# A change to a kernel

A Trainium2 kernel in raw Bass. Each change is traced through the code before it is run; then its result is given, and at the end why.

## The inputs

From the reference program:

~~~python
D_MODEL = 1024
BATCH = 1
SEQ = 256
DEPTH = 2
HEAD_DIM = 64
N_HEADS_A = 4
N_HEADS_B = 4
N_HEADS_C = 4
N_HEADS_D = 4
N_KV_D = 2
DIFF_DIM = HEAD_DIM // 2
IDX_HEADS = 8
IDX_DIM = 64
TOPK_MAX = 256
WINDOW = 128
BLOCK = 128
D_FF = 4 * D_MODEL
D_PLE = 256
ROPE_THETA = 10000.0
EPS = 1e-6
NEG_INF = -1e30
MIX_WIDTH = (N_HEADS_A + N_HEADS_B + N_HEADS_C + N_HEADS_D) * HEAD_DIM
SPLIT_WIDTHS = (
    N_HEADS_A * HEAD_DIM, N_HEADS_A * HEAD_DIM, N_HEADS_A * HEAD_DIM,
    IDX_HEADS * IDX_DIM, IDX_DIM, IDX_HEADS,
    N_HEADS_B * HEAD_DIM, N_HEADS_B * HEAD_DIM, N_HEADS_B * HEAD_DIM,
    N_HEADS_B,
    N_HEADS_C * HEAD_DIM, N_HEADS_C * HEAD_DIM, N_HEADS_C * HEAD_DIM,
    N_HEADS_D * HEAD_DIM, N_KV_D * HEAD_DIM, N_KV_D * HEAD_DIM,
)
D_IN = sum(SPLIT_WIDTHS)
D_MIX = D_MODEL
A_DIM = D_MIX // 4
A_GROUPS = 4
A_CHUNK = 128
B_HEAD_DIM = 128
B_DIM = D_MIX // 2
B_HEADS = B_DIM // B_HEAD_DIM
B_CONV = 4
B_CHUNK = 64
C_HEAD_DIM = 64
C_QBLOCK = 128
def setup_inputs(seed=0):
    out = dict(first_inputs(seed))
    for name, value in second_inputs(seed + 1).items():
        if name != "x":
            out[name + "_2"] = value
    return out
def setup_inputs(seed=0):
    import zlib
    import numpy as np
    out = dict(_drawn_inputs(seed))
    spreads = {}
    factors = {'lambda_q2': 3.304,
     'a_ln_g_2': 25.028,
     'a_ln_b_2': 28.665,
     'a_bs_2': 7.547,
     'b_norm_g_2': 14.982}
    for name, (base, spread) in spreads.items():
        noise = np.random.default_rng([zlib.crc32(name.encode()), seed]).standard_normal(out[name].shape)
        drawn = base * np.exp(spread * noise) if base else spread * noise
        out[name] = __import__('jax').numpy.asarray(drawn.astype(out[name].dtype))
    for name, factor in factors.items():
        out[name] = (out[name] * factor).astype(out[name].dtype)
    return out
~~~

## The kernel

This version passes the check below. Parts that the changes do not touch are left out, as marked.

~~~python
import math
from contextlib import ExitStack
import numpy as np
import concourse.bass as bass
from concourse import mybir
F32 = mybir.dt.float32
F32R = mybir.dt.float32r
I32 = mybir.dt.int32
U32 = mybir.dt.uint32
ALU = mybir.AluOpType
ACT = mybir.ActivationFunctionType
AX_X = mybir.AxisListType.X
P = 128
D = 1024
S = 256
NTB = S // P
KT = D // P
DEPTH = 2
# ... lines 19 to 21 left out
HD = 64
# ... lines 23 to 25 left out
A_Q, A_K, A_V, A_IQ, A_IK, A_IW = 0, 256, 512, 768, 1280, 1344
B_Q, B_K, B_V, B_F = 1352, 1608, 1864, 2120
C_Q, C_K, C_V = 2124, 2380, 2636
D_Q, D_K, D_V, D_IN = 2892, 3148, 3276, 3404
IDX_HEADS = 8
D_IN2 = 3336
H2 = 4
DK = 128
# ... lines 34 to 40 left out
N_TAPS = DEPTH * 4 * 12
ALPHA = (2.0 * DEPTH) ** 0.25
R = 5
H = 4
LEAD = 4
SLOT = 2048
HALF = FF2 // 2
# ... lines 48 to 74 left out
    for tb in range(NTB):
# ... lines 76 to 99 left out
        self.sem, self.made, self.seen = sem, 0, {}
    def next(self, who, n=1):
        self.seen[who] = self.seen.get(who, 0) + n
        return self.seen[who]
def build(nc, at, n_const, const_d, w, out_d):
# ... lines 105 to 123 left out
    xTh = sb("xTh", [P, KT, S], F32R)
# ... lines 125 to 128 left out
    VEC = sb("VEC", [P, 2, D])
# ... lines 130 to 132 left out
    AT_ = sb("AT_", [P, 8, P])
# ... lines 134 to 136 left out
    COLS = sb("COLS", [P, N_TAPS + 8])
# ... lines 138 to 141 left out
    G = ctx.enter_context(nc.psum_tensor("G", [P, 6, 512], F32))
    T = [G[:, 4 + i, :] for i in range(2)]
    Sp = ctx.enter_context(nc.psum_tensor("Sp", [P, 2, 512], F32))
    def c(name):
        o, n = at[name]
        return C[:, o:o + n]
    ident = c("ident")
# ... lines 149 to 154 left out
    p_bf, p_sink = small(8), small(8)
# ... lines 156 to 165 left out
    nsink = small(4)
# ... lines 167 to 170 left out
    iws, cums = small(16).rearrange("p (t h) -> p t h", t=2), small(8).rearrange("p (t h) -> p t h", t=2)
# ... lines 172 to 178 left out
    PROJ = ar(0, NTB * D_IN).rearrange("p (t n) -> p t n", t=NTB)
    o = NTB * D_IN
    QKT = ar(o, 21 * S).rearrange("p (b s) -> p b s", b=21)
# ... lines 182 to 184 left out
    ROPE_A = ar(o, 1024)
    ROPE_B = ar(o + 1024, 1024)
# ... lines 187 to 189 left out
    IDR = parts_at("IDR", arena_base, o, [P, P])
    MKC = parts_at("MKC", arena_base, o + 128, [P, 2 * P])
    MKS = parts_at("MKS", arena_base, o + 384, [P, 2 * P])
    NUP = ar(o + 640, 256)
# ... lines 194 to 201 left out
    IKD = AT_[:, 0:6, :].rearrange("p (q t) n -> p q t n", q=3)
    LF = sb("LF", [P, NTB, 4])
    GL = sb("GL", [P, NTB, 4])
    BETA = sb("BETA", [P, NTB, 4])
    ROT = sb("ROT", [P, 384])
    RCOS = ROT[:, 0:128].rearrange("p (t n) -> p t n", t=2)
    RSIN = ROT[:, 128:256].rearrange("p (t n) -> p t n", t=2)
    RCOS32 = ROT[:, 256:320].rearrange("p (t n) -> p t n", t=2)
    RSIN32 = ROT[:, 320:384].rearrange("p (t n) -> p t n", t=2)
# ... lines 211 to 282 left out
    c_loaded = [sig("first_tables_loaded"), sig("tables_loaded")]
# ... lines 284 to 291 left out
    w_used = sig("w_used")
# ... lines 293 to 296 left out
    g_dve, g_act = sig("g_taken_dve"), sig("g_taken_act")
    t_full = [sig("t_full0"), sig("t_full1")]
    t_taken = [sig("t_taken0"), sig("t_taken1")]
# ... lines 300 to 304 left out
    a2d, d2a = sig("act_to_dve"), sig("dve_to_act")
    d2p, p2d = sig("dve_to_pool"), sig("pool_to_dve")
    d2pe = sig("dve_to_pe")
# ... lines 308 to 317 left out
    c_rotated = sig("differential_heads_rotated")
    d_rotated = sig("sliding_heads_rotated")
    in_half = sig("last_columns_first_block")
# ... lines 321 to 333 left out
    n_use = {"pe": 0, "dve": 0, "act": 0}
    g_dve_in = [[], []]
    vec_free = []
    block = ctx.enter_context(nc.Block())
    def step(eng, ins, s):
# ... lines 339 to 344 stand in the diff
    def uses_rows(W, per=2):
        v = W.rearrange("(k p) n -> p k n", p=P)
        n = v.shape[1]
        return [[(v[:, k:k + per], None, per)] for k in range(0, n, per)]
    def uses_pair(Wg, Wu, ch):
# ... lines 350 to 356 stand in the diff
    whole_dve = []
# ... lines 358 to 365 stand in the diff
        whole_dve += range(len(TILES), len(TILES) + LEAD)
        for n0 in range(0, D_FF, 512):
            TILES += uses_cols(w["w_mlp_up"][l], n0, n0 + 512)
        TILES += uses_rows(w["w_mlp_down"][l])
        whole_dve += range(len(TILES), len(TILES) + 1 + LEAD)
        TILES += uses_rows(w["w_ple_proj"][l]) + uses_rows(w["w_ple_gate"][l])
# ... lines 372 to 393 left out
    def _(sp):
# ... lines 395 to 411 left out
        sp.dma_start(C[:, 0:c1], const_d[:, 0:c1]).then_inc(c_loaded[0].sem, 16)
        sp.dma_start(POS[:, :], w["positions"][0].rearrange("(t p) -> p t", p=P), allow_slow_non_contiguous=True).then_inc(pos_loaded.sem, 16)
        for tb in range(NTB):
            sp.dma_start(X[:, tb, :], w["x"][0, tb * P:(tb + 1) * P, :]).then_inc(x_loaded[tb].sem, 16)
        for n, use in enumerate(TILES):
            if n == R:
                small_parameters()
                sp.dma_start(C[:, c1:], const_d[:, c1:]).then_inc(c_loaded[1].sem, 16)
            if n >= R:
                sp.wait_ge(w_used.sem, n - R + 1)
            width = sum(x[2] for x in use)
# ... lines 423 to 428 left out
        def expert(i, e):
            ds = bass.ds(e, 1)
            for j in range(UNITS_E):
                u, c0 = j % KT, HALF * (j // (2 * KT) % 2)
                sp.wait_ge(w_used.sem, i * UNITS_E + (U0 + j - KT + 1))
# ... lines 434 to 439 left out
        sp.wait_ge(w_used.sem, U0)
# ... lines 441 to 447 left out
        for tb in range(NTB):
# ... lines 449 to 464 left out
    SCALE = {"a": HD ** -0.5, "b": HD ** -0.5, "c": 32 ** -0.5, "d": HD ** -0.5}
# ... lines 466 to 471 left out
    O_COL = {"a": 0, "b": 256, "c": 512, "d": 768, "e": 768}
    QK_COLS = [A_Q, A_Q + 128, A_K, A_K + 128, A_IQ, A_IQ + 128, A_IQ + 256, A_IQ + 384, ("twice", A_IK),
               B_Q, B_Q + 128, B_K, B_K + 128, C_Q, C_Q + 128, C_K, C_K + 128, D_Q, D_Q + 128, ("twice", D_K), ("twice", D_K + 64)]
# ... lines 475 to 484 stand in the diff
    N_ROWS = 16 * 2
    @block.tensor
    def _(pe):
# ... lines 488 to 501 left out
        def banks_free(banks):
# ... lines 503 to 505 left out
            if a:
                pe.wait_ge(g_act.sem, a)
# ... lines 508 to 512 left out
        def bank_free_t(i):
            if t_free[i]:
                pe.wait_ge(t_free[i][0].sem, t_free[i][1])
# ... lines 516 to 531 left out
        def cols_tile(slots, j, tb, width, bank, groups=range(4)):
# ... lines 533 to 538 left out
        def rows_tile(slots, m, ah, al, k0, n, tb, out, groups=range(4)):
# ... lines 540 to 549 left out
        def lead(src, ready, part, banks_of, slots_per_half, tail, after_first=None):
# ... lines 551 to 581 left out
        def first_cols(src, ready, widths, by, times=1):
# ... lines 583 to 610 left out
        def product_rows(ah, al, n_tiles, by, behind, tail):
            banks_free(range(4))
            for t in range(n_tiles - LEAD):
# ... lines 614 to 616 left out
                last.then_inc(w_used.sem, 1)
# ... lines 618 to 621 left out
            for tb in range(NTB):
                for j in range(LEAD):
# ... lines 624 to 630 left out
                    if tb:
                        last.then_inc(w_used.sem, 1)
# ... lines 633 to 635 left out
        def product_tokens(src, ready, by, tail, after_first=None):
# ... lines 637 to 639 left out
        pe.wait_ge(c_loaded[0].sem, 16)
        for l in range(DEPTH):
            def xn_block(tb):
                pe.wait_ge(xn_ready.sem, xn_ready.next("pe"))
            def x_block(tb):
                pe.wait_ge(d2pe.sem, d2pe.next("pe"))
# ... lines 646 to 649 left out
            def head_source(q, tb):
                col = QK_COLS[q]
# ... lines 652 to 654 left out
            def head_transposes(i, first, n):
                transposes(i, [(T[i][:, k * S + tb * P:k * S + tb * P + P], head_source(first + k, tb)) for k in range(n) for tb in range(NTB)],
                           act_takes=i == 0)
# ... lines 658 to 660 left out
            def index_dots(r):
                tb, h0, n = DOTS[r]
                if r:
                    pe.wait_ge(idx_taken.sem, len(DOTS) * l + r)
                for h in range(h0, h0 + n):
                    p0 = 64 * (h % 2)
                    last = pe.matmul(dot_map(sp2, tb, h), QKT[p0:p0 + 64, 4 + h // 2, tb * P:(tb + 1) * P], QKT[p0:p0 + 64, 8, 0:P * (tb + 1)],
                                     start=True, stop=True)
                last.then_inc(idx_s.sem, 1)
            for i in range(2, 5):
                b = 2 * (i % 2)
                banks_free([b, b + 1])
                for j in range(2):
                    slots = weights()
                    for tb in range(NTB):
                        last = cols_tile(slots, j, tb, 512, b + tb)
                    last.then_inc(w_used.sem, 1)
# ... lines 678 to 702 stand in the diff
                bh, bl = slot_cols_of(ring_hi, last_cols[j][0], width), slot_cols_of(ring_lo, last_cols[j][1], width)
                toks = slice(tb * P, (tb + 1) * P)
                for k in range(4):
                    kk = 4 * (j % 2) + k
                    last = product(bank[:, 0:width], xTh[:, kk, toks], xTl[:, kk, toks], bh[:, k, :], bl[:, k, :], kk == 0, kk == KT - 1)
                if tb:
                    last.then_inc(w_used.sem, 1)
                elif j % 2:
                    last.then_inc(in_half.sem, 1)
            for j in range(LEAD):
                last_cols.append(weights())
# ... lines 714 to 721 stand in the diff
                kind, j, tb = UNITS[u]
                nk = P * (tb + 1)
                out = g_map(u, nk)
                if kind == "a":
                    pe.wait_ge(mask_made.sem, NTB * l + tb + 1)
                if kind == "b" and tb == 0:
                    pe.wait_ge(d2pe.sem, d2pe.next("pe"))
# ... lines 729 to 887 left out
        for l in range(DEPTH):
            first_chunk(X, x_block, IN2_CHUNKS[0][1] - IN2_CHUNKS[0][0], ("act",))
            ones = c("upper1")[:, P:2 * P]
            for q, i in enumerate(SEQ2):
                n0, n1 = IN2_CHUNKS[i]
# ... lines 893 to 1064 left out
        for tb in range(NTB):
# ... lines 1066 to 1078 left out
        last = pe.matmul(Sp[:, 1, 16:24], ones, ANY[:, 1, :], start=False, stop=True)
# ... lines 1080 to 1157 left out
        for tb in range(NTB):
# ... lines 1159 to 1165 left out
    def _(act):
# ... lines 1167 to 1179 left out
        def met(n, ahead=H - 1):
            n_use["act"] += n
            high_parts(n_use["act"] + ahead)
        def full(n, ahead=H - 1):
            met(n, ahead)
            act.wait_ge(w_used.sem, n_use["act"])
# ... lines 1186 to 1188 left out
        def evac(dst):
            t1()
            n = dst.free_size()
            nc.scalar.activation(dst, T[1][:, 0:n].rearrange("p (k s) -> p k s", k=dst.shape[1]), ACT.Copy).then_inc(t_taken[1].sem, 1)
        def high_evac(i, dst):
            n_x[i] += 1
            act.wait_ge(x_full[i].sem, n_x[i])
            nc.scalar.activation(dst, T[i][:, :].rearrange("p (k s) -> p k s", k=dst.shape[1]), ACT.Copy).then_inc(x_hi[i].sem, 1)
        def high_evac_half(dst):
            high_evac(0, dst)
# ... lines 1199 to 1204 left out
        def mean_square(src, tb):
            nc.scalar.activation(XN[:, tb, :], src, ACT.Square, scale=D ** -0.5, accum_out=ssq[:, tb:tb + 1]).then_inc(s_ssq.sem, 1)
        def block_sum(tb):
            if tb == 0:
                act.wait_ge(g_half.sem, g_half.next("act"))
            else:
                act.wait_ge(w_used.sem, n_use["act"])
        def mean_square_of_product(tb, src=G):
            block_sum(tb)
            mean_square(src[:, 2 * tb:2 * tb + 2, :].rearrange("p b n -> p (b n)"), tb)
        def mean_square_of_x(tb):
            act.wait_ge(d2a.sem, d2a.next("act"))
            mean_square(X[:, tb, :], tb)
        def normed_in(n, of_product):
            met(n, 0)
            for tb in range(NTB):
                of_product(tb)
                met(0, 1 + 2 * tb)
                mean_square_of_x(tb)
                met(0, 2 + 2 * tb)
                block_evac(tb)
        def heads_evac(dst):
            act.wait_ge(p_full.sem, p_full.next("act"))
            n = dst.free_size()
            nc.scalar.activation(dst, T[0][:, 0:n].rearrange("p (k s) -> p k s", k=dst.shape[1]), ACT.Copy).then_inc(p_taken.sem, 1)
# ... lines 1230 to 1239 left out
        for l in range(DEPTH):
            if l == 0:
# ... lines 1242 to 1247 left out
                act.wait_ge(d2a.sem, d2a.next("act"))
                nc.scalar.activation(SN[:, :, :], KK_[:, :, :], ACT.Sin)
                nc.scalar.activation(SH[:, :, :], KK_[:, :, :], ACT.Sin, scale=0.5).then_inc(a2d.sem, 1)
# ... lines 1251 to 1268 stand in the diff
                    act.wait_ge(d2a.sem, d2a.next("act"))
# ... lines 1270 to 1299 stand in the diff
            heads_evac(QKT[:, QK_D:QK_D + 4, 0:P])
            act.wait_ge(w_used.sem, n_use["act"] + 2)
            columns_taken(5, 1, Sp[:, 0, :])
            for u in range(NU):
                for kb in range(UNITS[u][2] + 1):
                    heads_evac(PT[:, kb, :, :])
                if u == 5:
                    high_evac_half(xTh[:, 0:4, 0:P])
                if u == 9:
                    high_evac_half(xTh[:, 4:8, P:2 * P])
                if u + 2 < NU:
                    exps(u + 2)
                if u == 1:
                    act.wait_ge(w_used.sem, n_use["act"] + 3)
                    columns_taken(6, 1, Sp[:, 1, :])
                if u == 2:
                    heads_evac(QKT[:, QK_C:QK_C + 4, P:2 * P])
# ... lines 1317 to 1326 stand in the diff
                    b = 2 * (ch % 2)
                    nc.scalar.activation(HB[:, ch % 2, :, :], G[:, b:b + 2, :], ACT.Relu).then_inc(g_act.sem, 1)
                if ch:
# ... lines 1330 to 1340 left out
            nc.scalar.activation(PLR[:, 0, :], Sp[:, :, :].rearrange("p b n -> p (b n)"), ACT.Copy).then_inc(a2pe.sem, 1)
            met(1, 3)
            act.wait_ge(w_used.sem, n_use["act"])
            nc.scalar.activation(PLR[:, 1, :], Sp[:, :, :].rearrange("p b n -> p (b n)"), ACT.Copy).then_inc(a2d.sem, 1)
            met(0, 4)
            block_evac(1)
            def gate(tb):
                block_sum(tb)
                nc.scalar.activation(XN[:, tb, :], G[:, 2 * tb:2 * tb + 2, :].rearrange("p b n -> p (b n)"), ACT.Sigmoid).then_inc(g_act.sem, 1)
# ... lines 1350 to 1358 left out
        for l in range(DEPTH):
            block_evac(1)
            def norms(o_, between=None):
# ... lines 1362 to 1366 left out
                nc.scalar.activation(sq, sq, ACT.Exp, scale=-0.5).then_inc(a2d.sem, 1)
            def conv_silu(g):
                act.wait_ge(d2a.sem, d2a.next("act"))
# ... lines 1370 to 1380 left out
            for q, i in enumerate(SEQ2):
                n0, n1 = IN2_CHUNKS[i]
                b = 2 * (q % 2)
                full(2, H - 1 if q < len(SEQ2) - 1 else 0)
                if i in (0, 4):
# ... lines 1386 to 1388 left out
                    last.then_inc(g_act.sem, 1)
                elif i <= 3:
                    nc.scalar.activation(PAD[:, 4 * (i - 1) + 2:4 * i, 3:], G[:, b + 1, :].rearrange("p (m s) -> p m s", m=2), ACT.Copy).then_inc(g_act.sem, 1)
                else:
                    o_ = BA2 + (n0 - 2560)
                    nc.scalar.activation(P2[:, 1, o_:o_ + n1 - n0], G[:, b + 1, 0:n1 - n0], ACT.Copy).then_inc(g_act.sem, 1)
# ... lines 1395 to 1448 left out
            for tb in range(NTB):
                act.wait_ge(o_full.sem, o_full.next("act"))
                for h in range(H2):
                    last = nc.scalar.activation(SQ[:, (4 * tb + h) * P:(4 * tb + h + 1) * P], Sp[:, tb, h * P:(h + 1) * P], ACT.Square,
                                                scale=DK ** -0.5, accum_out=ms8[:, 4 * tb + h:4 * tb + h + 1])
# ... lines 1454 to 1533 left out
    def _(dve):
# ... lines 1535 to 1537 left out
        def do(ins, s=None):
            step(dve, ins, s or dstep)
        def low_parts(upto):
            while n_lo[0] < min(upto, U0):
# ... lines 1542 to 1545 left out
                v.tensor_tensor(ring_lo[:, n % R, cs], ring[:, n % R, cs], ring_hi[:, n % H, cs].bitcast(F32), ALU.subtract).then_inc(w_lo.sem, 1)
        def met(n, ahead=H - 1):
            n_use["dve"] += n
            low_parts(n_use["dve"] + ahead)
        def full(n, ahead=H - 1):
            met(n, ahead)
            dve.wait_ge(w_used.sem, n_use["dve"])
        def low_evac(i, dst, high):
            n_x[i] += 1
            dve.wait_ge(x_hi[i].sem, n_x[i])
            v.tensor_tensor(dst, T[i][:, :].rearrange("p (k s) -> p k s", k=dst.shape[1]), high.bitcast(F32), ALU.subtract).then_inc(x_taken[i].sem, 1)
        def block_sum(tb):
            if tb == 0:
                dve.wait_ge(g_half.sem, g_half.next("dve"))
            else:
                dve.wait_ge(w_used.sem, n_use["dve"])
        def t0():
            n_t[0] += 1
            dve.wait_ge(t_full[0].sem, n_t[0])
        def evac(dst):
            t0()
            n = dst.free_size()
            do(v.tensor_copy(dst, T[0][:, 0:n].rearrange("p (k s) -> p k s", k=dst.shape[1])), t_taken[0])
# ... lines 1569 to 1575 left out
        def rope(x, cos, sin, heads, width, ra, rb):
            xv = x.rearrange("p (h d) -> p h d", h=heads)
            n = heads * width
            a, b = ra[:, 0:n].rearrange("p (h d) -> p h d", h=heads), rb[:, 0:n].rearrange("p (h d) -> p h d", h=heads)
            hw = width // 2
            do(v.tensor_tensor(a, xv, cos.unsqueeze(1).to_broadcast([P, heads, width]), ALU.mult))
            do(v.tensor_tensor(b[:, :, 0:hw], xv[:, :, hw:], sin[:, 0:hw].unsqueeze(1).to_broadcast([P, heads, hw]), ALU.mult))
            do(v.tensor_tensor(b[:, :, hw:], xv[:, :, 0:hw], sin[:, hw:].unsqueeze(1).to_broadcast([P, heads, hw]), ALU.mult))
            return v.tensor_tensor(xv, a, b, ALU.add)
# ... lines 1585 to 1587 left out
        def g_tokens(tb, src=G):
            return src[:, 2 * tb:2 * tb + 2, :].rearrange("p b n -> p (b n)")
        def normed_product(tb, gain, src=G):
            dve.wait_ge(s_rstd.sem, s_rstd.next("dve"))
            do(v.scalar_tensor_tensor(XN[:, tb, :], g_tokens(tb, src), rstd[:, tb:tb + 1], gain, ALU.mult, ALU.mult), g_dve)
        def added_to_x(tb, s):
            if s is d2pe:
                by_halves(lambda cs: v.tensor_tensor(X[:, tb, cs], X[:, tb, cs], XN[:, tb, cs], ALU.add), s)
            else:
                do(v.tensor_tensor(X[:, tb, :], X[:, tb, :], XN[:, tb, :], ALU.add), s)
# ... lines 1598 to 1609 stand in the diff
                block_evac(tb)
        dve.wait_ge(c_loaded[0].sem, 16)
        def angles():
            dve.wait_ge(pos_loaded.sem, 16)
# ... lines 1614 to 1622 left out
        def rotations():
            dve.wait_ge(a2d.sem, a2d.next("dve"))
# ... lines 1625 to 1631 left out
        def lambda_sums():
            dve.wait_ge(loaded.sem, N_LOADED)
            for q in range(2):
                do(v.tensor_tensor(p_lam[:, 2 * q], p_lam[:, 2 * q], p_lam[:, 2 * q + 1], ALU.mult))
            do(v.tensor_reduce(lamt[:, 0:2], p_lam[:, 0], AX_X, ALU.add))
            do(v.tensor_reduce(lamt[:, 2:4], p_lam[:, 2], AX_X, ALU.add), d2a)
        def parameters():
            dve.wait_ge(a2d.sem, a2d.next("dve"))
            do(v.tensor_tensor(RWl[:, :, :], RW[:, :, :], RWh[:, :, :].bitcast(F32), ALU.subtract))
            do(v.tensor_tensor(lamt[:, 0:2], lamt[:, 2:4], lamt[:, 0:2], ALU.subtract))
            for l in range(DEPTH):
                lam0 = 0.8 - 0.6 * math.exp(-0.3 * l)
                do(v.tensor_scalar(lamt[:, l:l + 1], lamt[:, l:l + 1], lam0, None, ALU.subtract))
                do(v.tensor_scalar(p_sub[:, l, :], p_sub[:, l, :], 1.0 - lam0, None, ALU.mult))
            do(v.tensor_scalar(p_sink, p_sink, -1.0, None, ALU.mult))
        for l in range(DEPTH):
            lsl = slice(4 * l, 4 * l + 4)
            if l == 0:
                angles()
                for tb in range(NTB):
                    pre_norm(tb, VEC[:, 1, :])
                low_parts(1)
                block_evac(0)
                low_parts(2)
# ... lines 1656 to 1665 stand in the diff
                dve.wait_ge(idx_taken.sem, len(DOTS) * l + r + 1)
                for h in range(h0, h0 + n):
                    d = dot_map(DOT_R, tb, h)
                    if h == 0:
# ... lines 1670 to 1701 stand in the diff
                nm = c("nm")[:, 2 * P - nk:2 * P]
                if first == 0:
                    do(v.tensor_tensor(sc, sc, nm, ALU.subtract))
                for _ in range(first, last):
                    do(v.max(top8, sc))
                    do(v.match_replace(sc, top8, sc, TAKEN))
# ... lines 1708 to 1713 stand in the diff
                dve.wait_ge(scores.sem, scores.next("dve"))
                do(v.tensor_reduce(nmx[:, li, :], g_map(u, P * (tb + 1)), AX_X, ALU.max, negate=True))
                if kind == "d":
                    do(v.scalar_tensor_tensor(nmx[:, li, :], nmx[:, li, :], SCALE[kind], nsink, ALU.mult, ALU.min))
                    do(v.tensor_tensor(esk[:, li, :], nmx[:, li, :], nsink, ALU.subtract), maxed)
# ... lines 1719 to 1730 left out
            def out(u):
                kind, j, tb = UNITS[u]
                li = u % 2
                n = 2 if kind == "c" else 4
                dve.wait_ge(pv_done.sem, pv_done.next("dve"))
                o0 = O_COL[kind] + 128 * j
                dst = XN[:, tb, o0:o0 + 64 * n].rearrange("p (m d) -> p m d", m=n)
                src = T[1][:, 0:256].rearrange("p (m d) -> p m d", m=4)
                weights_ = rinv[:, li, :].unsqueeze(2).to_broadcast([P, 4, 64])
                if kind == "c":
                    both = AT_[:, 6:8, :].rearrange("p b (m d) -> p (b m) d", m=2)
                    do(v.tensor_tensor(both, src, weights_, ALU.mult))
                    do(v.tensor_tensor(dst, both[:, 0:2, :], both[:, 2:4, :], ALU.add), o_ready)
                else:
                    do(v.tensor_tensor(dst, src, weights_, ALU.mult), o_ready)
            def sublayer_squares(tb):
                oc = XN[:, tb, 512:768]
                cs = slice(4 * tb, 4 * tb + 4)
                do(v.tensor_tensor(SQC, oc, oc, ALU.mult))
                do(v.tensor_reduce(ms8[:, cs], SQC.rearrange("p (h n) -> p h n", h=4), AX_X, ALU.add))
                do(v.tensor_scalar(ms8[:, cs], ms8[:, cs], 1.0 / HD, EPS, ALU.mult, ALU.add), d2p)
            def sublayer_norm(tb):
                dve.wait_ge(p2d.sem, p2d.next("dve"))
                oh = XN[:, tb, 512:768].rearrange("p (h d) -> p h d", h=4)
                do(v.tensor_tensor(oh, oh, r8[:, 4 * tb:4 * tb + 4].unsqueeze(2).to_broadcast([P, 4, 64]), ALU.mult))
                do(v.tensor_tensor(oh, oh, p_sub[:, l, :].unsqueeze(1).to_broadcast([P, 4, 64]), ALU.mult), cd_ready)
            def low_evac_half(half, tb):
# ... lines 1758 to 1780 stand in the diff
            for u in range(NU):
                if u + 2 < NU:
# ... lines 1783 to 1794 stand in the diff
                    dve.wait_ge(g_act.sem, l * G_ACT + 2 * IN_N + ch + 1)
                    do(v.tensor_tensor(HB[:, ch % 2, :, :], HB[:, ch % 2, :, :], HB[:, ch % 2, :, :], ALU.mult), hb_ready)
                if ch:
# ... lines 1798 to 1813 left out
            def gated_embedding(tb):
                if tb == 0:
                    dve.wait_ge(a2d.sem, a2d.next("dve"))
                dve.wait_ge(g_act.sem, l * G_ACT + 2 * IN_N + 8 + 1 + tb)
# ... lines 1818 to 1858 left out
        for l in range(DEPTH):
            lsl = slice(4 * l, 4 * l + 4)
# ... lines 1861 to 1864 left out
            def dilated_masked(u):
                nk = P * (u + 1)
                nm = c(f"nm_dil{u}").unsqueeze(1)
# ... lines 1868 to 1904 left out
            for q, i in enumerate(SEQ2):
                n0, n1 = IN2_CHUNKS[i]
# ... lines 1907 to 1926 left out
                    do(v.tensor_tensor(WST, T[0][:, :].rearrange("p (g t) -> p g t", g=4), c("upper1")[:, 0:P].unsqueeze(1).to_broadcast([P, 4, P]), ALU.mult),
                       t_taken[0])
# ... lines 1929 to 2061 left out
        for tb in range(NTB):
# ... lines 2063 to 2065 left out
        for tb in range(NTB):
# ... lines 2067 to 2095 left out
        for tb in range(NTB):
# ... lines 2097 to 2151 left out
        for tb in range(NTB):
# ... lines 2153 to 2156 left out
    def _(pool):
        g = nc.gpsimd
        def load(dst, src, s=loaded):
# ... lines 2160 to 2180 left out
        def asked(dst, src, n, s_in=d2p, s_out=p2d):
# ... lines 2182 to 2184 left out
        def met(n, ahead=H - 1):
            n_lo[1] += n
            while n_lo[0] < min(n_lo[1] + ahead, U0):
                t = n_lo[0]
                n_lo[0] += 1
                if t in whole_dve:
                    continue
                cs = slice(of_dve(t), floats_of(TILES[t]))
                pool.wait_ge(w_hi.sem, t + 1)
                g.tensor_tensor(ring_lo[:, t % R, cs], ring[:, t % R, cs], ring_hi[:, t % H, cs].bitcast(F32), ALU.subtract).then_inc(w_lo_pool.sem, 1)
        def rope(x, cos, sin, heads, width, a, b, s=None):
            xv = x.rearrange("p (h d) -> p h d", h=heads)
            a, b = a.rearrange("p (h d) -> p h d", h=heads), b.rearrange("p (h d) -> p h d", h=heads)
            hw = width // 2
            step(pool, g.tensor_tensor(a, xv, cos.unsqueeze(1).to_broadcast([P, heads, width]), ALU.mult), pstep)
            step(pool, g.tensor_tensor(b[:, :, 0:hw], xv[:, :, hw:], sin[:, 0:hw].unsqueeze(1).to_broadcast([P, heads, hw]), ALU.mult), pstep)
            step(pool, g.tensor_tensor(b[:, :, hw:], xv[:, :, 0:hw], sin[:, hw:].unsqueeze(1).to_broadcast([P, heads, hw]), ALU.mult), pstep)
            step(pool, g.tensor_tensor(xv, a, b, ALU.add), s or pstep)
        def gains(q, name, l):
            vec_loaded[q].made += 16
            pool.dma_start(VEC[:, q, :], w[name][l].partition_broadcast(P)).then_inc(vec_loaded[q].sem, 16)
# ... lines 2206 to 2208 left out
        pool.wait_ge(c_loaded[0].sem, 16)
# ... lines 2210 to 2213 left out
        for l in range(DEPTH):
# ... lines 2215 to 2220 left out
            def rotated(col, heads, width, tb, s=None):
                cos, sin = (RCOS32, RSIN32) if width == 32 else (RCOS, RSIN)
                n = heads * width
                rope(PROJ[:, tb, col:col + n], cos[:, tb, :], sin[:, tb, :], heads, width, XN[:, 1, 0:n], XN[:, 1, 256:256 + n], s)
            def sliding(tb):
                rotated(D_Q, 4, 64, tb)
                rotated(D_K, 2, 64, tb)
                for q, col in enumerate((D_K, D_K + 64)):
# ... lines 2229 to 2244 stand in the diff
                asked(r8[:, 4 * tb:4 * tb + 4], ms8[:, 4 * tb:4 * tb + 4], 4)
            for q in range(2):
                gains_loaded(q)
# ... lines 2248 to 2259 left out
        for l in range(DEPTH):
            if l:
                pool.wait_ge(d2pe.sem, vec_free[2 * l - 1])
# ... lines 2263 to 2275 left out
            pool.wait_ge(g_act.sem, DEPTH * G_ACT + (l + 1) * len(IN2_CHUNKS))
# ... lines 2277 to 2293 left out
            pool.wait_ge(d2pe.sem, vec_free[2 * l])
# ... lines 2295 to 2325 left out
~~~

## The check

Each version is built for the chip and then run in the instruction-level simulator with its race detector on. The run must end, and the outputs must be finite and agree with the reference within bounds. A version can fail by a data race, a semaphore race, a deadlock, NaN or inf, wrong values, a read of memory that it has not written, or a refusal by the build. The simulator fills memory that was never written with NaN and refuses most reads of bytes that still belong to an earlier tile. The race detector takes semaphore waits and drains, with what follows from them, as order. Queue order serves between TensorE's matmuls and transposes, except in the row-tile case below; on another engine it does not order a compute instruction's write after an earlier compute instruction's read, whatever the distance. It also counts as data races, when nothing orders them, two engines on one PSUM bank and 32-partition quadrant, reads included; two matmuls from different row tiles of one tiling mode into one bank and quadrant; and two Pool instructions in which different Q7 cores both read or both write the same 16 partitions, the cores being counted from each operand's start partition. A wait on an engine's compute instruction covers its earlier compute instructions. Most reads of SBUF or PSUM bytes last written under another tensor's name are refused, padding included.

## Change 1, to the kernel above

~~~diff
--- before.py
+++ after.py
@@ -339,6 +339,14 @@
         ins.then_inc(s.sem, 1)
         s.made += 1
         eng.wait_ge(s.sem, s.made)
+    def uses_pieces(W, pieces):
+        uses, c0 = [[], []], 0
+        for n0, n1 in pieces:
+            v = W[:, n0:n1].rearrange("(j k p) n -> j p k n", j=2, p=P)
+            for j in range(2):
+                uses[j].append((v[j], c0, n1 - n0))
+            c0 += n1 - n0
+        return uses
     def uses_cols(W, n0, n1):
         v = W[:, n0:n1].rearrange("(j k p) n -> j p k n", j=2, p=P)
         return [[(v[j], 0, n1 - n0)] for j in range(2)]
@@ -350,7 +358,9 @@
         g = Wg[:, ch * CH2:(ch + 1) * CH2].rearrange("(j k p) n -> j p k n", j=2, p=P)
         u = Wu[:, ch * CH2:(ch + 1) * CH2].rearrange("(j k p) n -> j p k n", j=2, p=P)
         return [[(g[j], 0, CH2), (u[j], CH2, CH2)] for j in range(2)]
-    IN_CHUNKS = [(n, min(n + 512, D_IN)) for n in range(0, D_IN, 512)]
+    IN_CHUNKS = [[(A_IQ, A_IK)], [(A_IK, A_IK + 512)], [(A_Q, A_V)], [(A_IK + 512, A_IK + 1024)], [(A_IK + 1024, A_IK + 1536)],
+                 [(A_IK + 1536, A_IK + 2048)], [(A_V, A_IQ), (A_IK + 2048, D_IN)]]
+    assert sorted(x for ch in IN_CHUNKS for x in ch) == [(0, 512), (512, 768), (768, 1280), (1280, 1792), (1792, 2304), (2304, 2816), (2816, 3328), (3328, D_IN)]
     IN2_CHUNKS = [(0, 512), (512, 1024), (1024, 1536), (1536, 2048), (2048, 2560), (2560, 3072), (3072, D_IN2)]
     SEQ2 = [0, 1, 2, 3, 5, 6, 4]
     TILES = []
@@ -358,8 +368,8 @@
     for l in range(DEPTH):
         if l:
             whole_dve += range(len(TILES), len(TILES) + LEAD)
-        for n0, n1 in IN_CHUNKS:
-            TILES += uses_cols(w["w_in"][l], n0, n1)
+        for pieces in IN_CHUNKS:
+            TILES += uses_pieces(w["w_in"][l], pieces)
         whole_dve += range(len(TILES), len(TILES) + LEAD)
         rows = uses_rows(w["w_out"][l])
         TILES += rows[2:] + rows[:2]
@@ -475,10 +485,13 @@
     def g_map(u, nk):
         h = G[:, 2 * (u % 2):2 * (u % 2) + 2, :].rearrange("p b (m s) -> p (b m) s", m=2)
         return h[:, :, 0:nk]
-    QK_A = [(0, 2), (2, 2), (4, 2), (6, 2), (8, 1)]
+    QK_A = [(0, 2), (2, 2)]
+    QK_I = [(4, 2), (6, 2), (8, 1)]
     QK_B = [(9, 2), (11, 2)]
     QK_C, QK_D = 13, 17
     N_CHOOSE = TOPK // 8
+    LOW_AT = (1, 2, 4, 6)
+    CHOOSE_AT = (0, 3, 4, 5)
     IN_N = len(IN_CHUNKS)
     G_ACT = 2 * IN_N + 8 + NTB
     N_LOADED = 16 * 13
@@ -678,25 +691,29 @@
                     if (i, j) == (2, 1) and l == 0:
                         pe.wait_ge(rows_loaded.sem, N_ROWS)
                         transposes(0, [(T[0][:, 0:N_TAPS], TAPS), (T[0][:, N_TAPS:N_TAPS + 8], ABS)])
+                    if (i, j) == (2, 1):
+                        pe.wait_ge(d2pe.sem, d2pe.next("pe"))
+                        head_transposes(0, *QK_I[0])
+                        head_transposes(1, *QK_I[1])
                     if (i, j) == (3, 0):
+                        pe.wait_ge(d2pe.sem, d2pe.next("pe"))
+                        head_transposes(0, *QK_I[2])
+                        head_transposes(1, *QK_B[0])
+                    if (i, j) == (3, 1):
+                        bank_free_t(0)
+                        index_dots(0)
+                    if (i, j) == (4, 0):
+                        pe.wait_ge(d2pe.sem, d2pe.next("pe"))
                         head_transposes(0, *QK_A[0])
                         head_transposes(1, *QK_A[1])
-                    if (i, j) == (3, 1):
-                        pe.wait_ge(d2pe.sem, d2pe.next("pe"))
-                        head_transposes(0, *QK_A[2])
-                        head_transposes(1, *QK_A[3])
-                    if (i, j) == (4, 0):
-                        head_transposes(0, *QK_A[4])
-                        head_transposes(1, *QK_B[0])
+                        index_dots(1)
                     if (i, j) == (4, 1):
-                        bank_free_t(0)
-                        bank_free_t(1)
-                        index_dots(0)
                         head_transposes(0, *QK_B[1])
+                        index_dots(2)
                 for tb in range(NTB):
                     chunk_made([b + tb], ("act",))
             last_cols = []
-            widths = [n1 - n0 for n0, n1 in IN_CHUNKS[5:]]
+            widths = [sum(n1 - n0 for n0, n1 in pieces) for pieces in IN_CHUNKS[5:]]
             def last_columns(j, tb):
                 bank = Sp[:, j // 2, :] if tb else G[:, 2 - 2 * (j // 2), :]
                 width = widths[j // 2]
@@ -714,8 +731,6 @@
                 if j % 2 == 0:
                     banks_free([2 - j])
                 last_columns(j, 0)
-                if j < 2:
-                    index_dots(1 + j)
                 if j % 2:
                     chunk_made([3 - j], ("act",))
             def logits(u):
@@ -1251,18 +1266,33 @@
                 high_parts(LEAD)
                 block_evac(1)
             def columns_taken(i, tb, src):
-                n0, n1 = IN_CHUNKS[i]
-                nc.scalar.activation(PROJ[:, tb, n0:n1], src[:, 0:n1 - n0], ACT.Copy).then_inc(g_act.sem, 1)
+                c0 = 0
+                for n0, n1 in IN_CHUNKS[i]:
+                    last = nc.scalar.activation(PROJ[:, tb, n0:n1], src[:, c0:c0 + n1 - n0], ACT.Copy)
+                    c0 += n1 - n0
+                last.then_inc(g_act.sem, 1)
             def dots_taken(r):
                 act.wait_ge(idx_s.sem, idx_s.next("act"))
                 if r:
                     act.wait_ge(d2a.sem, d2a.next("act"))
                 nc.scalar.activation(DOT_R, Sp[:, :, :].rearrange("p b n -> p (b n)"), ACT.Relu).then_inc(idx_taken.sem, 1)
+            def tables():
+                if l == 0:
+                    act.wait_ge(c_loaded[1].sem, 16)
+                nc.scalar.activation(IDR[:, :], ident, ACT.Copy)
+                nc.scalar.activation(MKC[:, :], c("nm"), ACT.Copy, scale=-1.0)
+                nc.scalar.activation(MKS[:, :], c("nm_slide"), ACT.Copy, scale=-1.0)
+                nc.scalar.activation(NUP, c("upper1"), ACT.Copy, scale=-1.0 / SCALE["b"])
             for i in range(5):
+                full(1)
+                if i == 3:
+                    heads_evac(QKT[:, 8:9, :])
+                    evac(QKT[:, 9:11, :])
                 if i == 4:
-                    heads_evac(QKT[:, 4:6, :])
-                    evac(QKT[:, 6:8, :])
-                full(2)
+                    heads_evac(QKT[:, 0:2, :])
+                    evac(QKT[:, 2:4, :])
+                    dots_taken(1)
+                full(1)
                 for tb in range(NTB):
                     columns_taken(i, tb, G[:, 2 * (i % 2) + tb, :])
                 if i == 2 and l == 0:
@@ -1270,30 +1300,22 @@
                     nc.scalar.activation(RWh[:, :, :], RW[:, :, :], ACT.Copy)
                     nc.scalar.activation(lamt, lamt, ACT.Exp).then_inc(a2d.sem, 1)
                 if i == 2:
-                    heads_evac(QKT[:, 0:2, :])
-                    evac(QKT[:, 2:4, :])
+                    heads_evac(QKT[:, 4:6, :])
+                    evac(QKT[:, 6:8, :])
                 if i == 3:
-                    if l == 0:
-                        act.wait_ge(c_loaded[1].sem, 16)
-                    nc.scalar.activation(IDR[:, :], ident, ACT.Copy)
-                    nc.scalar.activation(MKC[:, :], c("nm"), ACT.Copy, scale=-1.0)
-                    nc.scalar.activation(MKS[:, :], c("nm_slide"), ACT.Copy, scale=-1.0)
-                    nc.scalar.activation(NUP, c("upper1"), ACT.Copy, scale=-1.0 / SCALE["b"])
-            heads_evac(QKT[:, 8:9, :])
-            evac(QKT[:, 9:11, :])
-            dots_taken(0)
+                    dots_taken(0)
+                    tables()
             heads_evac(QKT[:, 11:13, :])
             met(0, LEAD)
-            dots_taken(1)
-            act.wait_ge(in_half.sem, 2 * l + 1)
-            columns_taken(5, 0, G[:, 2, :])
             dots_taken(2)
-            act.wait_ge(in_half.sem, 2 * l + 2)
-            columns_taken(6, 0, G[:, 0, :])
             act.wait_ge(d2a.sem, d2a.next("act"))
             step(act, nc.scalar.activation(GL[:, :, :], GL[:, :, :], ACT.Abs), astep)
             step(act, nc.scalar.activation(GL[:, :, :], GL[:, :, :], ACT.Exp, scale=-1.0), astep)
             nc.scalar.activation(GL[:, :, :], GL[:, :, :], ACT.Ln, bias=c("one")).then_inc(a2d.sem, 1)
+            act.wait_ge(in_half.sem, 2 * l + 1)
+            columns_taken(5, 0, G[:, 2, :])
+            act.wait_ge(in_half.sem, 2 * l + 2)
+            columns_taken(6, 0, G[:, 0, :])
             heads_evac(QKT[:, QK_C:QK_C + 4, 0:P])
             exps(0)
             exps(1)
@@ -1317,10 +1339,13 @@
                 if u == 3:
                     heads_evac(QKT[:, QK_D:QK_D + 4, P:2 * P])
                     high_evac_half(xTh[:, 4:8, 0:P])
-                if u < 4:
+                if u in LOW_AT:
                     met(1, LEAD)
-            high_evac_half(xTh[:, 0:4, P:2 * P])
-            normed_in(4, lambda tb: mean_square_of_product(tb, G if tb else Sp))
+            def mixed(tb):
+                mean_square_of_product(tb, G if tb else Sp)
+                if tb == 0:
+                    high_evac_half(xTh[:, 0:4, P:2 * P])
+            normed_in(4, mixed)
             for ch in range(9):
                 if ch < 8:
                     full(2)
@@ -1598,12 +1623,14 @@
         def pre_norm(tb, gain):
             dve.wait_ge(s_rstd.sem, s_rstd.next("dve"))
             by_halves(lambda cs: v.scalar_tensor_tensor(XN[:, tb, cs], X[:, tb, cs], rstd[:, tb:tb + 1], gain[:, cs], ALU.mult, ALU.mult), xn_ready)
-        def normed_in(n, addend, gain):
+        def normed_in(n, addend, gain, beside=None):
             met(n, 0)
             g_half.next("dve")
             for tb in range(NTB):
                 addend(tb)
                 added_to_x(tb, d2a)
+                if beside and tb == 0:
+                    beside()
                 met(0, 1 + 2 * tb)
                 pre_norm(tb, gain)
                 met(0, 2 + 2 * tb)
@@ -1656,10 +1683,9 @@
                 rotations()
                 low_parts(LEAD)
                 block_evac(1)
-            def rotate(col, heads, width):
-                cos, sin = (RCOS32, RSIN32) if width == 32 else (RCOS, RSIN)
+            def rotate(col, heads, s=None):
                 for tb in range(NTB):
-                    do(rope(PROJ[:, tb, col:col + heads * width], cos[:, tb, :], sin[:, tb, :], heads, width, ROPE_A, ROPE_B))
+                    do(rope(PROJ[:, tb, col:col + heads * 64], RCOS[:, tb, :], RSIN[:, tb, :], heads, 64, ROPE_A, ROPE_B), s if tb else None)
             def add_dots(r, s=None):
                 tb, h0, n = DOTS[r]
                 sc = NMA[:, tb, 0:P * (tb + 1)]
@@ -1670,32 +1696,6 @@
                         do(v.tensor_scalar(sc, d, iws[:, tb, 0:1], None, ALU.mult))
                     else:
                         do(v.scalar_tensor_tensor(sc, d, iws[:, tb, h:h + 1], sc, ALU.mult, ALU.add), s if h == h0 + n - 1 else None)
-            for i in range(5):
-                met(2)
-                dve.wait_ge(g_act.sem, l * G_ACT + 2 * (i + 1))
-                if i == 0:
-                    rotate(A_Q, 8, 64)
-                if i == 1 and l == 0:
-                    lambda_sums()
-                if i == 2 and l == 0:
-                    t0()
-                    do(v.tensor_copy(COLS[:, :], T[0][:, 0:N_TAPS + 8]), t_taken[0])
-                if i == 3 and l == 0:
-                    parameters()
-                    dve.wait_ge(c_loaded[1].sem, 16)
-                if i == 2:
-                    rotate(A_IQ, 9, 64)
-                    do(v.tensor_scalar(iws, PROJ[:, :, A_IW:A_IW + 8], IDX_HEADS ** -0.5 * HD ** -0.5, None, ALU.mult))
-                    for tb in range(NTB):
-                        do(v.tensor_copy(IKD[:, 0, tb, :].rearrange("p (r d) -> p r d", r=2),
-                                         PROJ[:, tb, A_IK:A_IK + 64].unsqueeze(1).to_broadcast([P, 2, 64])), d2pe if tb else None)
-            add_dots(0, d2a)
-            met(0, LEAD)
-            add_dots(1, d2a)
-            add_dots(2)
-            do(v.tensor_tensor(LF[:, :, :], PROJ[:, :, B_F:B_F + 4], p_bf[:, lsl].unsqueeze(1).to_broadcast([P, NTB, 4]), ALU.add))
-            do(v.tensor_copy(GL[:, :, :], LF[:, :, :]), d2a)
-            do(v.tensor_copy(nsink.rearrange("p (i j) -> p i j", i=2), p_sink[:, lsl].rearrange("p (j i) -> p i j", i=2)))
             def choose(tb, first, last):
                 nk = P * (tb + 1)
                 sc = NMA[:, tb, 0:nk]
@@ -1708,6 +1708,39 @@
                 if last == N_CHOOSE:
                     do(v.tensor_scalar(sc, sc, TAKEN, -BIG, ALU.not_equal, ALU.mult))
                     do(v.tensor_tensor(MKA[:, tb, 0:nk], sc, nm, ALU.subtract), mask_made)
+            for i in range(5):
+                met(1)
+                if i == 1 and l == 0:
+                    lambda_sums()
+                if i == 2 and l == 0:
+                    t0()
+                    do(v.tensor_copy(COLS[:, :], T[0][:, 0:N_TAPS + 8]), t_taken[0])
+                if i == 4:
+                    add_dots(0, d2a)
+                met(1)
+                dve.wait_ge(g_act.sem, l * G_ACT + 2 * (i + 1))
+                if i == 0:
+                    rotate(A_IQ, 8, d2pe)
+                if i == 1:
+                    rotate(A_IK, 1)
+                    do(v.tensor_scalar(iws, PROJ[:, :, A_IW:A_IW + 8], IDX_HEADS ** -0.5 * HD ** -0.5, None, ALU.mult))
+                    for tb in range(NTB):
+                        do(v.tensor_copy(IKD[:, 0, tb, :].rearrange("p (r d) -> p r d", r=2),
+                                         PROJ[:, tb, A_IK:A_IK + 64].unsqueeze(1).to_broadcast([P, 2, 64])), d2pe if tb else None)
+                if i == 2:
+                    rotate(A_Q, 8, d2pe)
+                if i == 3 and l == 0:
+                    parameters()
+                    dve.wait_ge(c_loaded[1].sem, 16)
+            add_dots(1, d2a)
+            met(0, LEAD)
+            do(v.tensor_tensor(LF[:, :, :], PROJ[:, :, B_F:B_F + 4], p_bf[:, lsl].unsqueeze(1).to_broadcast([P, NTB, 4]), ALU.add))
+            do(v.tensor_copy(GL[:, :, :], LF[:, :, :]), d2a)
+            do(v.tensor_copy(nsink.rearrange("p (i j) -> p i j", i=2), p_sink[:, lsl].rearrange("p (j i) -> p i j", i=2)))
+            choose(0, 0, N_CHOOSE)
+            add_dots(2)
+            dve.wait_ge(a2d.sem, a2d.next("dve"))
+            do(v.scalar_tensor_tensor(LF[:, :, :], LF[:, :, :], 0.0, GL[:, :, :], ALU.min, ALU.subtract), d2pe)
             def maxima(u):
                 kind, j, tb = UNITS[u]
                 li = u % 2
@@ -1758,23 +1791,17 @@
                 ks, toks = slice(4 * half, 4 * half + 4), slice(tb * P, (tb + 1) * P)
                 low_evac(0, xTl[:, ks, toks], xTh[:, ks, toks])
             def between(u):
-                if u == 0:
-                    dve.wait_ge(a2d.sem, a2d.next("dve"))
-                    do(v.scalar_tensor_tensor(LF[:, :, :], LF[:, :, :], 0.0, GL[:, :, :], ALU.min, ALU.subtract), d2pe)
-                if u < 2:
-                    choose(0, u * N_CHOOSE // 2, (u + 1) * N_CHOOSE // 2)
-                elif u < 6:
-                    choose(1, (u - 2) * N_CHOOSE // 4, (u - 1) * N_CHOOSE // 4)
+                if u in (1, 6):
+                    sublayer_squares(u // 5)
                 if u in (2, 7):
-                    sublayer_squares(u // 5)
-                if u in (3, 8):
                     sublayer_norm(u // 5)
-                if 1 <= u < 5:
+                if u == 3:
+                    low_evac_half(1, 0)
+                if u in CHOOSE_AT:
+                    n = CHOOSE_AT.index(u)
+                    choose(1, n * N_CHOOSE // 4, (n + 1) * N_CHOOSE // 4)
+                if u in LOW_AT:
                     met(1, LEAD)
-                if u == 5:
-                    low_evac_half(0, 0)
-                if u == 9:
-                    low_evac_half(1, 1)
             maxima(0)
             maxima(1)
             weigh(0)
@@ -1783,12 +1810,13 @@
                     maxima(u + 2)
                 if u + 1 < NU:
                     weigh(u + 1)
+                if u == 5:
+                    low_evac_half(0, 0)
+                if u == 9:
+                    low_evac_half(1, 1)
+                out(u)
                 between(u)
-                out(u)
-                if u == 3:
-                    low_evac_half(1, 0)
-            low_evac_half(0, 1)
-            normed_in(4, lambda tb: normed_product(tb, VEC[:, 0, :], G if tb else Sp), VEC[:, 1, :])
+            normed_in(4, lambda tb: normed_product(tb, VEC[:, 0, :], G if tb else Sp), VEC[:, 1, :], lambda: low_evac_half(0, 1))
             for ch in range(9):
                 if ch < 8:
                     met(2)
@@ -2229,16 +2257,15 @@
                     last = g.tensor_copy(IKD[:, 1 + q, tb, :].rearrange("p (r d) -> p r d", r=2),
                                          PROJ[:, tb, col:col + 64].unsqueeze(1).to_broadcast([P, 2, 64]))
                 last.then_inc(d_rotated.sem, 1)
+            def differential(tb):
+                rotated(C_Q, 8, 32, tb)
+                rotated(C_K, 8, 32, tb, c_rotated)
             pool.wait_ge(g_act.sem, l * G_ACT + 10)
-            for tb in range(NTB):
-                rotated(C_Q, 8, 32, tb)
+            differential(0)
             pool.wait_ge(g_act.sem, l * G_ACT + 11)
-            rotated(C_K, 8, 32, 0, c_rotated)
-            pool.wait_ge(g_act.sem, l * G_ACT + 12)
             sliding(0)
+            differential(1)
             pool.wait_ge(g_act.sem, l * G_ACT + 13)
-            rotated(C_K, 8, 32, 1, c_rotated)
-            pool.wait_ge(g_act.sem, l * G_ACT + 14)
             sliding(1)
             gains(1, "norm_pre_mlp", l)
             for tb in range(NTB):
~~~

### Trace

**Step 1. Hunks in order.**
- `uses_pieces`: one tile may hold several column pieces. It touches the ring slots.
- `IN_CHUNKS`: new order 768-1280, 1280-1792, 0-512, 1792-2304, 2304-2816, 2816-3328, then 512-768 with 3328-3404. It touches `PROJ`, G banks and `g_act`.
- `QK_A`, `QK_I`, `LOW_AT = (1, 2, 4, 6)`, `CHOOSE_AT`: placement constants.
- - TensorE: the index heads' transposes and `index_dots` move earlier, the A_Q and A_K transposes later; two more `d2pe` waits; T banks and Sp.
- TensorE last columns: `index_dots` leaves that loop; widths are sums.
- ScalarE: `columns_taken` by pieces, `tables()`, `full(2)` split, dots earlier, GL before the last columns.
- ScalarE unit loop: `if u < 4: met(1, LEAD)` becomes `if u in LOW_AT`; the last `high_evac_half` moves into `mixed`.
- VectorE: `beside`, rotation order, `choose(0)` and LF before the units, `between` after `out`.
- Pool: `differential`, with waits at 10, 11 and 13.

**Step 2. Do the pieces cover the columns and fit a slot?** The assert lists 0-512, 512-768, 768-1280, 1280-1792, 1792-2304, 2304-2816, 2816-3328 and 3328-3404, with no gap. The last chunk is 256+76 = 332 wide, and the old last chunk 3072-3404 was also 332. `columns_taken(6, ...)` reads src 0-256 and 256-332. Its increment sits on the last piece, and a wait on an engine's instruction covers the earlier piece. The layout agrees.

**Step 3. Are head columns in PROJ before their transposes?** The A_IQ transposes at (2,1) wait on the first `d2pe`, from `rotate(A_IQ, 8, d2pe)` after `g_act` 2. At (3,0) the second `d2pe` is the IKD copy, issued after `g_act` 4. QK_B[0] is columns 1352-1608, all in chunk 1, so that wait covers it. At (4,0) the third `d2pe` is A_Q, after `g_act` 6. QK_B[1] is 1608-1864 and needs chunk 3. Its bank T[0] was last used by QK_A[0], whose `heads_evac(QKT[:, 0:2, :])` follows `columns_taken(3, ...)` on ScalarE. If the transposes wait for the bank, as `bank_free_t` suggests, the read is ordered. The fourth `d2pe`, LF, serves the "b" logits. Increments and waits pair up.

**Step 4. Can the dots deadlock?** At (3,1) `bank_free_t(0)` waits for the evacuation of QKT 8. ScalarE does that in i=3 after `full(1)`, needing `w_used` 7, which (3,0) gave. `dots_taken(0)` follows. TensorE at (4,0) runs `index_dots(1)` after `idx_taken` 1. VectorE in i=4 calls `met(1)`, n_use 9, so low parts up to tile 11. This needs high part 11, made by ScalarE's first `full(1)` of i=4, before `dots_taken(1)`. Then `add_dots(0, d2a)` frees `dots_taken(1)`. ScalarE's second `full(1)` makes tile 12, which VectorE's second `met(1)` wants. The chain has no cycle. The `d2a` order is add_dots(0), add_dots(1), GL, and ScalarE consumes it in that order.

**Step 5. Is T[0] shared safely at (2,1) in layer 0?** VectorE's `t0()` now comes after one `met(1)`: n_use 5, low parts through tile 7. Tile 5 is among them, so TensorE reaches the TAPS transposes and VectorE takes them. No stall appears.

**Step 6. Is `choose(0)` too early?** It runs after `add_dots(0)` and `add_dots(1)`. `DOTS` is left out; two banks hold eight heads of 128 or four of 256, which suits round 0 being all of tb 0. The masks are still produced tb 0, then tb 1, matching `NTB * l + tb + 1`. The constant `nm` is waited for at i=3 in layer 0.

**Step 7. Do the Pool waits cover their columns?** After 10, chunks 3 and 4 are present for both blocks, so C_Q and C_K (2124-2636) are written. Count 11 is chunk 5 tb 0, covering D_Q and D_K (2892-3276); 13 is chunk 5 tb 1. Each read is behind its writer.

**Step 8. Which waits use `n_use` as a base while `met` moved?** Let base be `n_use["act"]` after the five chunks: ten tiles per layer, as two `full(1)` calls equal one `full(2)`. `met(0, LEAD)` adds nothing. The four last tiles bring `w_used` to base+1 through base+4, since `last_columns` increments in `if tb:`. For tb=1, `bank = Sp[:, j // 2, :]`; j=2 and j=3 accumulate into Sp[:, 1, :], and j=3 closes with `kk == KT - 1`.

The first read waits `n_use["act"] + 2`, base+2, for `columns_taken(5, 1, Sp[:, 0, :])`: right. The second, at u=1, waits `n_use["act"] + 3`.

By hand in the old loop: u=0 ends with `met(1, LEAD)`, so at u=1 n_use is base+1 and the wait is base+4. In the new loop: u=0 is not in `LOW_AT`; at u=1 the column read stands above `if u in LOW_AT`. So n_use is still base, and the wait is base+3. That is the end of j=2 only; j=3, k rows 4 to 7, is not covered.

**Step 9. Does another wait cover j=3?** ScalarE at u=1 has also taken PT of unit 1 and run `exps(3)`, which depend on TensorE's transposes and logits. If TensorE issues `last_columns(3, 1)` before those, order follows, since matmuls complete in program order. Its place is in the left-out lines 729-887. The printed ScalarE code relies on `w_used` for exactly this read. Without another cover, ScalarE reads Sp bank 1 while TensorE still accumulates into the same bank and quadrants; the Trainium skill's PSUM page makes that a collision and asks for a guard by bank × quadrant.

**Step 10. Remaining places.** Moving `between` after `out` keeps `sublayer_squares` behind `out(0)` and `out(1)`, and behind `out(6)` for tb 1. Low evacuations keep their order: half 1 tb 0 at u=3, half 0 tb 0 at u=5, half 1 tb 1 at u=9. The last half moves behind the first block's sum on both engines; this stalls only if TensorE needs it for that sum, which the left-out lines decide. Later `LOW_AT` tiles, the fourth now at u=6, likewise depend on hidden product positions. By u=6 the four `met(1)` calls still total four.

**Step 11. Weighing.** The order, columns, dots and Pool counts hold. The one printed fault is the offset `+ 3`, one tile short since no `met` comes at u=0. Met first, it would be a data race on Sp[:, 1, :] between TensorE's j=3 matmuls and ScalarE's copy. It would vanish only if hidden TensorE order puts j=3 before unit 1's transposes or unit 3's logits. The forecast is a data race, with that reservation.

Verdict before the run: it fails with a data race (chance of passing: 36 in 100).

### Result

The version failed with a data race.

~~~text
PsumBankConflict: PSUM bank conflict (core 0): Activation READ(Sp) and the earlier PE WRITE(Sp) both use PSUM bank 7, partitions 0-31, and nothing orders them: the earlier instruction is PE instruction #448 and engine Activation is only synchronized with PE instructions through #432.
Prior Instruction I-1649 :  PE Matmult out=[dt.float32@Sp_set+512:[[1024, 128], [1, 332]]] in=[dt.float32r@ring_hi_set+3044:[[8192, 128], [1, 332]], dt.float32r@xTl_set+1920:[[2048, 128], [1, 128]]] start_tensor_calc=False stop_tensor_calc=True tile_size=(128, 128) tile_position=(0, 0)  update:S[w_used]++1
Current Instruction I-9894 : ACT Activation wait:S[w_used]>=13 out=[dt.float32@ARENA_set+3916:[[17472, 128], [1, 256]]] in=[dt.float32@Sp_set+512:[[1024, 128], [1, 256]], 0, 1, 0] func=ActivationFunctionType.Copy 
~~~

## Trying a fix

Step 8 of the trace found this. In layer 0 its base is 10, so ScalarE's `w_used` >= 13 is the `+ 3` wait. PE instruction #448, the 332-wide write into Sp at offset 512 with stop set, is j=3 and raises the count to 14; the wait needs `+ 4`.

~~~diff
--- before.py
+++ after.py
@@ -1333,5 +1333,5 @@
                     exps(u + 2)
                 if u == 1:
-                    act.wait_ge(w_used.sem, n_use["act"] + 3)
+                    act.wait_ge(w_used.sem, n_use["act"] + 4)
                     columns_taken(6, 1, Sp[:, 1, :])
                 if u == 2:
~~~

With no `met` at u=0, `+ 4` restores the threshold that the passing version had at u=1: 14 in layer 0, after j=3 has closed its sum in Sp bank 1. The earlier `+ 2` read stays right. No deadlock is expected, since the old loop waited for the same count at the same place. The remaining risk is a second fault in the moved `LOW_AT` tiles, the A_V columns or the deferred half of `xTh`, whose TensorE users are left out. Chance of passing: 85 in 100.

The patched version passed the check.

The pass confirms that one missing count was what the detector objected to, and no second fault showed; the patched version was not run on a chip. The patch cures the fault: the read now waits for the last matmul into its bank, which is no more order than it needs. The change stays whole. Moving the `met(1, LEAD)` of u=1 above the read would also restore the sum, but was not run.

## Why change 1 failed

A read of a finished sum must be ordered after the last matmul of that sum, by its own wait or by other order. The Trainium skill's PSUM page gives the ground: TensorE writing while ScalarE reads one bank and quadrant is an unarbitrated hardware error with wrong data. Before the change, the `met` at u=0 supplied the missing count. A run of the failing version on the chip could thus read wrong values and end with that error; none was made.

The trace in hindsight. Step 8 decided it and holds. The recounts in steps 2, 3, 4, 5 and 7 hold too: 332 columns, tile 11, tile 7, and `g_act` 10, 11 and 13. The first result settles step 9's doubt: no hidden order covers j=3. Step 6 guessed at `DOTS`, and step 10 left product positions to unseen lines; the patched version keeps both arrangements and passes the check.

To carry over. When a change moves a call that advances a running count, recompute by hand every wait computed from that count, with or without a constant, between the old place and the new one, even where the wait line itself is untouched.
